# A change to a kernel

A Trainium2 kernel in Tile for eight cores. Each change is traced through the code before it is run; then its result is given, and at the end why.

## The inputs

From the reference program:

~~~python
D_MODEL = 1024
BATCH = 1
SEQ = 256
DEPTH = 2
N_A = DEPTH // 2
N_B = DEPTH - N_A
H_A = 16
NOPE_A = 64
ROPE_A = 32
V_A = 64
Q_LORA = 768
KV_LORA = 256
WIDTH_A = H_A * V_A
QBLOCK = 128
H_B = 16
HD_B = 64
WIDTH_B = H_B * HD_B
MOBA_BLOCK = 256
MOBA_TOPK = 3
QCHUNK = 8
THETA = 10000.0
LN_EPS = 1e-5
RMS_EPS = 1e-6
ALPHA = (2 * DEPTH) ** 0.25
BETA = (8 * DEPTH) ** (-0.25)
kernel_name = "yoco_mla_moba_gated_deepnorm"
_drawn_inputs = setup_float32
def setup_float32(seed: int = 0) -> dict:
    key = jax.random.key(0)
    ks = jax.random.split(key, 14)
    def nrm(k, shape, fan_in, scale=1.0):
        return jax.random.normal(k, shape, jnp.float32) * (scale * fan_in ** -0.5)
    x = jax.random.normal(ks[0], (BATCH, SEQ, D_MODEL), jnp.float32)
    mla_w_in = nrm(ks[1], (N_A, D_MODEL, Q_LORA + KV_LORA + ROPE_A + WIDTH_A), D_MODEL)
    mla_q_norm = 1.0 + 0.02 * jax.random.normal(ks[2], (N_A, Q_LORA), jnp.float32)
    mla_kv_norm = 1.0 + 0.02 * jax.random.normal(ks[3], (N_A, KV_LORA), jnp.float32)
    mla_w_uq = nrm(ks[4], (N_A, Q_LORA, H_A * (NOPE_A + ROPE_A)), Q_LORA)
    mla_w_ukv = nrm(ks[5], (N_A, KV_LORA, H_A * (NOPE_A + V_A)), KV_LORA)
    mla_w_o = nrm(ks[6], (N_A, WIDTH_A, D_MODEL), WIDTH_A, BETA)
    moba_w_kv = nrm(ks[7], (D_MODEL, 2 * WIDTH_B), D_MODEL)
    moba_w_in = nrm(ks[8], (N_B, D_MODEL, 2 * WIDTH_B), D_MODEL)
    moba_w_o = nrm(ks[9], (N_B, WIDTH_B, D_MODEL), WIDTH_B, BETA)
    ln_g = 1.0 + 0.02 * jax.random.normal(ks[10], (DEPTH, D_MODEL), jnp.float32)
    ln_b = 0.02 * jax.random.normal(ks[11], (DEPTH, D_MODEL), jnp.float32)
    return {"x": x, "mla_w_in": mla_w_in, "mla_q_norm": mla_q_norm, "mla_kv_norm": mla_kv_norm,
            "mla_w_uq": mla_w_uq, "mla_w_ukv": mla_w_ukv, "mla_w_o": mla_w_o,
            "moba_w_kv": moba_w_kv, "moba_w_in": moba_w_in, "moba_w_o": moba_w_o,
            "ln_g": ln_g, "ln_b": ln_b}
def setup_float32(seed=0):
    import zlib
    import numpy as np
    out = dict(_drawn_inputs(seed))
    spreads = {}
    factors = {'mla_q_norm': 8.0, 'mla_kv_norm': 8.0}
    for name, (base, spread) in spreads.items():
        noise = np.random.default_rng([zlib.crc32(name.encode()), seed]).standard_normal(out[name].shape)
        drawn = base * np.exp(spread * noise) if base else spread * noise
        out[name] = __import__('jax').numpy.asarray(drawn.astype(out[name].dtype))
    for name, factor in factors.items():
        out[name] = (out[name] * factor).astype(out[name].dtype)
    return out
def setup_inputs():
    return {k: jnp.asarray(v).astype(jnp.bfloat16) for k, v in setup_float32(0).items()}
~~~

## The kernel

This version passes the check below.

~~~python
import numpy as np
import ml_dtypes
import concourse.bass as bass
from concourse import mybir
BF = mybir.dt.bfloat16
F16 = mybir.dt.float16
F32 = mybir.dt.float32
AF = mybir.ActivationFunctionType
ALU = mybir.AluOpType
AX = mybir.AxisListType
ALPHA = 4.0 ** 0.25
SCA = 96.0 ** -0.5
G8 = [list(range(8))]
CORES = ("core_a", "core_b", "hbm")
def input_shard_spec():
    return {
        "mla_q_norm": (None, CORES),
        "mla_kv_norm": (None, CORES),
        "mla_w_uq": (None, None, CORES),
        "mla_w_ukv": (None, None, CORES),
        "mla_w_o": (None, None, CORES),
    }
def _tables():
    def rope(dim):
        inv = (10000.0 ** (-np.arange(0, dim, 2, dtype=np.float64) / dim))
        ang = np.arange(256, dtype=np.float64)[:, None] * inv[None, :]
        ang = np.concatenate([ang, ang], -1)
        return np.cos(ang).T, np.sin(ang).T
    ca, sa = rope(32)
    cb, sb = rope(64)
    p = np.arange(128)
    csum = np.where((p[:, None] < 64) & (p[:, None] % 32 == p[None, :] % 32), 1.0, 0.0)
    cA = np.ascontiguousarray(np.concatenate([np.concatenate([ca, sa, ca, sa], 0), csum], 1).astype(np.float16))
    perm = np.zeros((128, 128))
    for h in range(2):
        for j in range(64):
            o = h * 64 + j
            if j < 32:
                perm[h * 64 + j + 32, o] = -1.0
            else:
                perm[h * 64 + j - 32, o] = 1.0
    blk = np.where((p[:, None] % 32) == (p[None, :] % 32), 1.0 / 1024.0, 0.0)
    cB = np.concatenate([perm, blk, np.concatenate([cb, cb], 0), np.concatenate([sb, sb], 0)], 1)
    cB = np.ascontiguousarray(cB.astype(ml_dtypes.bfloat16))
    sel = np.zeros((16, 130), ml_dtypes.bfloat16)
    sel[1::2, 0:128] = 1.0
    sel[0::2, 128] = 1.0
    sel[1::2, 129] = 1.0
    im = np.concatenate([np.eye(128), np.where(p[:, None] > p[None, :], -1e30, 0.0)], 1)
    return cA, cB, sel, im.astype(ml_dtypes.bfloat16)
def kernel(tc, ins, outs):
    nc = tc.nc
    PE, ACT, DVE, POOL, SP = nc.tensor, nc.scalar, nc.vector, nc.gpsimd, nc.sync
    E = mybir.EngineType
    cA_np, cB_np, sel_np, im_np = _tables()
    im_d = nc.inline_tensor(im_np, name="ident_mask")
    cA_d = nc.inline_tensor(cA_np, name="ropetab_a")
    cB_d = nc.inline_tensor(cB_np, name="const_b")
    sel_d = nc.inline_tensor(sel_np, name="sel_c")
    w_in = ins["mla_w_in"][0]
    kp = "(k p) n -> p k n"
    pk = "(p k) n -> p k n"
    with tc.sbuf_pool(name="sb", bufs=1) as sb, tc.psum_pool(name="ps", bufs=6) as ps, \
            tc.psum_pool(name="pd", bufs=1) as pdp, tc.psum_pool(name="po", bufs=1) as pop, \
            tc.manual_schedule(engines={E.PE, E.Activation, E.DVE, E.SP}):
        def S(name, shape, dt=BF):
            return sb.tile(shape, dt, name=name)
        def PS(name, shape, dt=F32):
            return ps.tile(shape, dt, name=name, tag="ps")
        x = S("x", [128, 2, 1024])
        im = S("im", [128, 2, 128])
        SP.dma_start(out=x[:, 0], in_=ins["x"][0][0:128, :])
        ACT.dma_start(out=im[:], in_=im_d[:].rearrange("p (a b) -> p a b", a=2))
        ACT.dma_start(out=x[:, 1], in_=ins["x"][0][128:256, :])
        pid = SP.partition_id()
        ident, mask = im[:, 0], im[:, 1]
        ACT.preload_act_table_set("natural_log_exp_and_others")
        wc = S("wc", [128, 8, 128])
        SP.dma_start(out=wc[:, :, 96:128], in_=w_in[:, bass.ds(pid * 32 + 768, 32)].rearrange(kp, p=128))
        for i in range(2):
            SP.dma_start(out=wc[:, 4 * i:4 * i + 4, 0:96],
                         in_=w_in[i * 512:(i + 1) * 512, bass.ds(pid * 96, 96)].rearrange(kp, p=128))
        gcol = S("gcol", [128, 1])
        ACT.dma_start(out=gcol[0:96], in_=ins["mla_q_norm"][0:1].rearrange("o n -> n o"))
        ACT.dma_start(out=gcol[96:128], in_=ins["mla_kv_norm"][0:1].rearrange("o n -> n o"))
        wkr = S("wkr", [128, 8, 4, 32])
        SP.dma_start(out=wkr[:, :, 0], in_=w_in[:, 1024:1056].rearrange(kp, p=128))
        wukv = S("wukv", [128, 2, 256])
        SP.dma_start(out=wukv[:], in_=ins["mla_w_ukv"][0].rearrange(pk, p=128))
        wuq = S("wuq", [128, 6, 192])
        SP.dma_start(out=wuq[:], in_=ins["mla_w_uq"][0].rearrange(pk, p=128))
        cAt = S("cA", [128, 384], F16)
        SP.dma_start(out=cAt[:], in_=cA_d[:])
        cA, csum = cAt[:, 0:256], cAt[:, 256:384]
        sel = S("sel", [16, 130])
        SP.dma_start(out=sel[:], in_=sel_d[:])
        dz = S("dz", [128, 512])
        DVE.memset(dz[:, 0:256], 0.0)
        ones = S("ones", [128, 128])
        sel2 = S("sel2", [128, 2])
        epsr = S("epsr", [128, 2], F32)
        bg = S("bg", [128, 8, 33])
        CC = S("CC", [128, 2, 33])
        DVE.memset(dz[:, 256:512], 0.0)
        DVE.memset(ones[:], 1.0)
        DVE.memset(epsr[:, 0:1], 1e-6)
        DVE.memset(epsr[:, 1:2], 1e-5)
        DVE.memset(sel2[:], 0.0)
        DVE.memset(sel2[0:96, 0:1], 1.0)
        DVE.memset(sel2[96:128, 1:2], 1.0)
        DVE.memset(bg[:], 0.0)
        DVE.memset(CC[:], 0.0)
        pidv = DVE.partition_id()
        pd = pdp.tile([128, 512], F32, name="pdummy")
        pob = pop.tile([128, 256], F32, name="pO")
        def warm(n, cols=512):
            for _ in range(n):
                PE.matmul(pd[:, 0:cols], dz[:, 0:128], dz[:, 0:cols], start=True, stop=True)
        warm(12, 256)
        xT = S("xT", [128, 8, 256])
        for t in range(2):
            for h in range(2):
                pt = PS("ptx", [128, 4, 128], BF)
                for k in range(4):
                    PE.transpose(pt[:, k], x[:, t, (4 * h + k) * 128:(4 * h + k + 1) * 128], ident)
                (DVE.tensor_copy if h == 0 else ACT.copy)(xT[:, 4 * h:4 * h + 4, t * 128:(t + 1) * 128], pt[:])
        pc = PS("pc", [128, 256])
        for k in range(8):
            PE.matmul(pc[:], wc[:, k], xT[:, k], start=k == 0, stop=k == 7)
        cT = S("cT", [128, 256], F16)
        DVE.tensor_scalar(cT[:], pc[:], gcol[:], None, op0=ALU.mult)
        cg = S("cg", [128, 8, 256], F16)
        def gather(dst, pieces, kind, stream):
            with tc.collective(replica_groups=G8, shared_outs=[dst], sems=1, stream=stream) as cc:
                (r,) = cc.sems
                inc = 0
                for d, s_, pat in pieces:
                    inc += cc.remote_dma_broadcast_einops(d, s_, remote_sem=r, **{kind: pat[0]}, sizes=pat[1])
                cc.wait_inc(r, inc, acquire=[dst])
                return cc.last_trigger
        AG = ("R p f -> S p R f", None)
        A2A = ("R p S f -> S p R f", None)
        tr1 = gather(cg[:], [(cg[:, 0:6], cT[0:96], ("R (a b) f -> S (R a) b f", dict(a=16, b=6))),
                             (cg[:, 6:8], cT[96:128], ("R (a b) f -> S (R a) b f", dict(a=16, b=2)))], "repeat", "e1")
        def gate_on(d, trig):
            tc.add_manual_dep(
                d.ins, trig.ins.name,
                mybir.DependencyInfo(mybir.DependencyClass.Sync, mybir.DependencyReason.DATA),
                reason="after send",
            )
        warm(2)
        sq = S("sq", [128, 256])
        ACT.activation(sq[:], pc[:], AF.Square)
        pss = PS("pss", [2, 256])
        PE.matmul(pss[:], sel2[:], sq[:], start=True, stop=True)
        ssl = S("ssl", [2, 2, 256])
        ACT.copy(ssl[:, 0], pss[:])
        DVE.tensor_copy(wkr[:, :, 1, 16:32], wkr[:, :, 0, 0:16])
        DVE.tensor_scalar(wkr[:, :, 1, 0:16], wkr[:, :, 0, 16:32], -1.0, None, op0=ALU.mult)
        DVE.tensor_copy(wkr[:, :, 2:4], wkr[:, :, 0:2])
        wukv_h = wukv[:].rearrange("p k (h a) -> p k h a", h=2)
        wkn = S("wkn", [128, 2, 128])
        wv = S("wv", [128, 2, 128])
        DVE.tensor_copy(wkn[:].rearrange("p k (h a) -> p k h a", h=2), wukv_h[:, :, :, 0:64])
        DVE.tensor_copy(wv[:].rearrange("p k (h a) -> p k h a", h=2), wukv_h[:, :, :, 64:128])
        ssl_lo = DVE.tensor_tensor(ssl[:, 1], pss[:], ssl[:, 0], op=ALU.subtract)
        ssg = S("ssg", [16, 2, 256])
        gather(ssg[:], [(ssg[:], ssl[:], ("R p a f -> S (R p) a f", None))], "repeat", "e1s")
        wgt = S("wgt", [128, 8, 128])
        d = SP.dma_start(out=wgt[:], in_=w_in[:, bass.ds(pid * 128 + 1056, 128)].rearrange(kp, p=128))
        gate_on(d, ssl_lo)
        vec = S("vec", [17, 128])
        SP.dma_start(out=vec[0:8], in_=ins["ln_g"][0].rearrange("(k p) -> k p", p=128))
        SP.dma_start(out=vec[8:16], in_=ins["ln_b"][0].rearrange("(k p) -> k p", p=128))
        SP.dma_start(out=vec[16:17], in_=ins["ln_g"][0:1, bass.ds(pid * 128, 128)])
        wo = S("wo", [128, 8, 128])
        SP.dma_start(out=wo[:], in_=ins["mla_w_o"][0].rearrange(pk, p=128))
        wB = S("wB", [128, 8, 4, 128])
        def load_wb(i):
            nm, base = (("kv", 0), ("in", 0), ("in", 1024), ("kv", 1024))[i]
            src = ins["moba_w_kv"] if nm == "kv" else ins["moba_w_in"][0]
            return SP.dma_start(out=wB[:, :, i], in_=src[:, bass.ds(pid * 128 + base, 128)].rearrange(kp, p=128))
        for i in range(3):
            load_wb(i)
        cB = S("cB", [128, 768])
        perm, blk = cB[:, 0:128], cB[:, 128:256]
        cosB, sinB = cB[:, 256:512], cB[:, 512:768]
        pkr = PS("pkr", [128, 256])
        for k in range(8):
            PE.matmul(pkr[:], wkr[:, k].rearrange("p a b -> p (a b)"), xT[:, k], start=k == 0, stop=k == 7)
        wq = S("wq", [128, 6, 2, 128])
        wuq_h = wuq[:].rearrange("p k (h a) -> p k h a", h=2)
        wqr = wq[:, :, 1].rearrange("p k (h a) -> p k h a", h=2)
        DVE.tensor_copy(wq[:, :, 0].rearrange("p k (h a) -> p k h a", h=2), wuq_h[:, :, :, 0:64])
        DVE.tensor_copy(wqr[:, :, :, 0:32], wuq_h[:, :, :, 64:96])
        DVE.tensor_copy(wqr[:, :, :, 48:64], wuq_h[:, :, :, 64:80])
        DVE.tensor_scalar(wqr[:, :, :, 32:48], wuq_h[:, :, :, 80:96], -1.0, None, op0=ALU.mult)
        kt = S("kt", [128, 256], F16)
        kR = S("kR", [128, 256], F16)
        DVE.tensor_tensor(kt[:], pkr[:], cA, op=ALU.mult)
        pK = PS("pK", [128, 256])
        for k in range(2):
            PE.matmul(pK[:], wkn[:, k], cg[:, 6 + k], start=k == 0, stop=k == 1)
        pmk = PS("pmk", [128, 260])
        for a in range(2):
            PE.matmul(pmk[:, 0:256], sel[:, 0:128], ssg[:, a], start=a == 0, stop=a == 1)
        for t in range(2):
            for a in range(2):
                PE.matmul(pmk[:, 256 + 2 * t:258 + 2 * t], ssg[:, a, t * 128:(t + 1) * 128], sel[:, 128:130], start=a == 0,
                          stop=a == 1)
        pks = PS("pks", [128, 256])
        PE.matmul(pks[:], csum, kt[:], start=True, stop=True)
        ACT.copy(kR[:], pks[:])
        pqn = PS("pqn", [128, 256])
        for k in range(6):
            PE.matmul(pqn[:], wq[:, k, 0], cg[:, k], start=k == 0, stop=k == 5)
        pqr = PS("pqr", [128, 256])
        for k in range(6):
            PE.matmul(pqr[:], wq[:, k, 1], cg[:, k], start=k == 0, stop=k == 5)
        pV = PS("pV", [128, 2, 128])
        for t in range(2):
            for k in range(2):
                PE.matmul(pV[:, t], cg[:, 6 + k, t * 128:(t + 1) * 128], wv[:, k], start=k == 0, stop=k == 1)
        rkv = S("rkv", [128, 256], F32)
        ACT.activation(rkv[:], pmk[:, 0:256], AF.Ln, bias=epsr[:, 0:1], scale=1.0 / 256)
        ACT.activation(rkv[:], rkv[:], AF.Exp, scale=-0.5)
        qn = S("qn", [128, 256], F16)
        qr = S("qr", [128, 256], F16)
        kn = S("kn", [128, 256], F16)
        ACT.activation(qn[:], pqn[:], AF.Copy, scale=SCA)
        rc = S("rc", [128, 2, 2], F32)
        for a, n in ((0, 768), (1, 256)):
            ACT.activation(rc[:, :, a], pmk[:, 256:260].rearrange("p (t a) -> p t a", t=2)[:, :, a], AF.Ln,
                           bias=epsr[:, 0:1], scale=1.0 / n)
        ACT.activation(rc[:], rc[:], AF.Exp, scale=-0.5)
        DVE.tensor_tensor(kn[:], pK[:], rkv[:], op=ALU.mult)
        nrc = S("nrc", [128, 2, 2], F32)
        DVE.scalar_tensor_tensor(qr[:], pqr[:], SCA, cA, op0=ALU.mult, op1=ALU.mult)
        DVE.tensor_scalar(nrc[:], rc[:], -1.0, None, op0=ALU.mult)
        vA = S("vA", [128, 2, 128])
        for t in range(2):
            ACT.activation(vA[:, t], pV[:, t], AF.Copy, scale=rc[:, t, 1:2])
        class Attn:
            def __init__(self, nm, pairs, v, gate, out, scales, mid):
                blks = [(1, 0), (1, 1), (0, 0), (0, 1)]
                L = {0: 128, 1: 256}
                pS = {th: PS(f"{nm}S{th[0]}{th[1]}", [128, 256]) for th in blks}
                neg = S(nm + "neg", [128, 2, 2], F32)
                junk = S(nm + "junk", [128, 4, 256])
                P = S(nm + "P", [128, 2, 384])
                sm = S(nm + "sm", [128, 2, 2], F32)
                PT = S(nm + "PTs", [128, 6, 128])
                def p_of(t, h):
                    return P[:, h, 128:384] if t else P[:, h, 0:128]
                for t, h in blks:
                    PE.matmul(pS[t, h][:, t * 128:(t + 1) * 128], mask, ident, start=True, stop=False, skip_group_check=True)
                for i, (q, k) in enumerate(pairs):
                    for t, h in blks:
                        hs = slice(h * 64, (h + 1) * 64)
                        PE.matmul(pS[t, h][:, 0:L[t]], q[hs, t * 128:(t + 1) * 128], k[hs, 0:L[t]], start=False,
                                  stop=i == len(pairs) - 1, skip_group_check=True)
                mid("S")
                for t, h in blks:
                    if scales is None:
                        DVE.tensor_reduce(neg[:, t, h:h + 1], pS[t, h][:, 0:L[t]], axis=AX.X, op=ALU.max, negate=True)
                    else:
                        DVE.tensor_scalar(junk[:, 2 * t + h, 0:L[t]], pS[t, h][:, 0:L[t]], scales[t][1], None, op0=ALU.mult,
                                          op1=ALU.min, accum_out=neg[:, t, h:h + 1])
                mid("red")
                for t, h in blks:
                    ACT.activation(p_of(t, h), pS[t, h][:, 0:L[t]], AF.Exp, bias=neg[:, t, h:h + 1],
                                   scale=scales[t][0] if scales is not None else 1.0, accum_out=sm[:, t, h:h + 1])
                    if (t, h) == (1, 1):
                        mid("exp1")
                mid("exp")
                pO = pob
                pT1 = [PS(nm + f"PT1{h}", [128, 2, 128], BF) for h in range(2)]
                for h in range(2):
                    DVE.reciprocal(sm[:, 1, h:h + 1], sm[:, 1, h:h + 1])
                    DVE.tensor_scalar(p_of(1, h), p_of(1, h), sm[:, 1, h:h + 1], None, op0=ALU.mult)
                    for j in range(2):
                        PE.transpose(pT1[h][:, j], p_of(1, h)[:, j * 128:(j + 1) * 128], ident)
                    warm(2)
                DVE.tensor_copy(PT[:, 2:4], pT1[0][:])
                mid("n1")
                DVE.tensor_copy(PT[:, 4:6], pT1[1][:])
                DVE.reciprocal(sm[:, 0], sm[:, 0])
                for h in range(2):
                    DVE.tensor_scalar(p_of(0, h), p_of(0, h), sm[:, 0, h:h + 1], None, op0=ALU.mult)
                mid("n0")
                pT0 = PS(nm + "PT0", [128, 2, 128], BF)
                def pv(t):
                    b0 = 2 if t else 0
                    for h in range(2):
                        for j in range(t + 1):
                            PE.matmul(pO[h * 64:(h + 1) * 64, t * 128:(t + 1) * 128], v[:, j, h * 64:(h + 1) * 64],
                                      PT[:, b0 + h * (t + 1) + j], start=j == 0, stop=j == t, skip_group_check=True)
                pv(1)
                for h in range(2):
                    PE.transpose(pT0[:, h], p_of(0, h), ident)
                warm(1)
                ACT.copy(PT[:, 0:2], pT0[:])
                pv(0)
                mid("end")
                for t in (1, 0):
                    c = slice(t * 128, (t + 1) * 128)
                    self.last = DVE.tensor_tensor(out[:, c], pO[:, c], gate[:, c], op=ALU.mult)
        class Silu:
            def __init__(self, nm):
                self.nm = nm
                self.e = S(nm + "_e", [128, 256], F32)
                self.out = S(nm, [128, 256], F32)
            def a(self, g_ap):
                self.g = g_ap
                ACT.activation(self.e[:], self.g, AF.Exp, scale=-1.0)
            def b(self):
                DVE.tensor_scalar(self.e[:], self.e[:], 2.0 ** 62, None, op0=ALU.min)
            def c(self):
                ACT.activation(self.e[:], self.e[:], AF.Ln, bias=1.0)
            def d(self):
                ACT.activation(self.e[:], self.e[:], AF.Exp, scale=-1.0)
            def e_(self):
                DVE.tensor_tensor(self.out[:], self.e[:], self.g, op=ALU.mult)
        sA = Silu("sgA")
        def midA(i):
            if i == "S":
                p_gate = PS("pg", [128, 256])
                for k in range(8):
                    PE.matmul(p_gate[:], wgt[:, k], xT[:, k], start=k == 0, stop=k == 7)
                sA.g = p_gate[:]
                warm(5)
            elif i == "exp1":
                sA.a(sA.g)
            elif i == "exp":
                pass
            elif i == "n1":
                sA.b()
                sA.c()
                sA.d()
            elif i == "n0":
                sA.e_()
            elif i == "end":
                warm(4)
        oA = S("oA", [128, 256])
        atA = Attn("A", [(qn, kn), (qr, kR)], vA, sA.out, oA, [(rc[:, t, 0:1], nrc[:, t, 0:1]) for t in range(2)], midA)
        og = S("og", [128, 8, 256])
        tr2 = gather(og[:], [(og[:], oA[:], ("R (a b) f -> S (R a) b f", dict(a=16, b=8)))], "repeat", "e2")
        gate_on(load_wb(3), atA.last)
        SP.dma_start(out=cB[:], in_=cB_d[:])
        pv = PS("pvec", [128, 18], BF)
        PE.transpose(pv[:, 0:17], vec[:], im[0:17, 0, 0:17])
        vcol = S("vcol", [128, 17], F32)
        DVE.tensor_copy(vcol[:], pv[:, 0:17])
        DVE.tensor_copy(bg[:, :, 0], vcol[:, 8:16])
        DVE.tensor_copy(bg[:, :, 32], vcol[:, 0:8])
        xa = S("xa", [128, 2, 256], F32)
        DVE.tensor_scalar(xa[:, 0], xT[:, bass.ds(pidv, 1), :].rearrange("p o f -> p (o f)"), ALPHA, None, op0=ALU.mult)
        DVE.tensor_scalar(xa[:, 1], xa[:, 0], vcol[:, 16:17], None, op0=ALU.mult)
        pbw = PS("pbw", [33, 384])
        for k in range(8):
            PE.matmul(pbw[:], bg[:, k], wB[:, k, 0:3].rearrange("p a b -> p (a b)"), start=k == 0, stop=k == 7)
        bw = S("bw", [33, 4, 128])
        ACT.copy(bw[:, 0:3], pbw[:].rearrange("p (a b) -> p a b", a=3))
        py = PS("py", [128, 256])
        for k in range(8):
            PE.matmul(py[:], wo[:, k], og[:, k], start=k == 0, stop=k == 7)
        zg = S("zg", [128, 256])
        DVE.scalar_tensor_tensor(zg[:], py[:], vcol[:, 16:17], xa[:, 1], op0=ALU.mult, op1=ALU.add)
        zG = S("zG", [128, 8, 256])
        tr3 = gather(zG[:], [(zG[:], zg[:], AG)], "repeat", "e3")
        zb = S("zb", [128, 2, 256])
        DVE.tensor_tensor(zb[:, 0], py[:], xa[:, 0], op=ALU.add)
        ACT.activation(zb[:, 1], zb[:, 0], AF.Square)
        warm(3)
        pst = PS("pst", [128, 2, 2])
        for i in range(2):
            for t in range(2):
                PE.matmul(pst[:, i, t:t + 1], zb[:, i, t * 128:(t + 1) * 128], ones[:, 0:1], start=True, stop=True)
        stl = S("stl", [128, 4], F32)
        stl_i = DVE.tensor_copy(stl[:], pst[:].rearrange("p a b -> p (a b)"))
        st = S("st", [128, 8, 4], F32)
        gather(st[:], [(st[:], stl[:], AG)], "repeat", "e3s")
        zr = S("zr", [128, 8, 32])
        gather(zr[:], [(zr[:], zb[:, 0].rearrange("p (s f) -> p s f", s=8), A2A)], "rearrange", "e3r")
        tabs = S("tabs", [128, 4, 256])
        wo2 = S("wo2", [128, 8, 1024])
        for i in range(4):
            d = SP.dma_start(out=wo2[:, 2 * i:2 * i + 2], in_=ins["moba_w_o"][0][i * 256:(i + 1) * 256].rearrange(kp, p=128))
            if i == 0:
                gate_on(d, stl_i)
                for j, (nm, l) in enumerate((("ln_g", 0), ("ln_b", 0), ("ln_g", 1), ("ln_b", 1))):
                    SP.dma_start(out=tabs[:, j],
                                 in_=ins[nm][l].rearrange("(g c) -> g c", g=4).unsqueeze(1).to_broadcast([4, 32, 256]))
        pG = [PS(f"pB{i}", [128, 256]) for i in range(2)]
        def proj(i, p, ks=range(8)):
            for k in ks:
                PE.matmul(p[:], wB[:, k, i], zG[:, k], start=k == 0, stop=False, skip_group_check=True)
        pbv = PS("pbv", [33, 128])
        for k in range(8):
            PE.matmul(pbv[:], bg[:, k], wB[:, k, 3], start=k == 0, stop=k == 7)
        ACT.copy(bw[:, 3], pbv[:])
        warm(3)
        proj(0, pG[0])
        s4 = S("s4", [128, 2, 2], F32)
        DVE.tensor_reduce(s4[:].rearrange("p a b -> p (a b)"), st[:].rearrange("p r f -> p f r"), axis=AX.X, op=ALU.add)
        mv = S("mv", [128, 2, 2], F32)
        DVE.scalar_tensor_tensor(mv[:, 0], s4[:, 0], -1.0 / 1024 ** 2, s4[:, 0], op0=ALU.mult, op1=ALU.mult)
        DVE.scalar_tensor_tensor(mv[:, 1], s4[:, 1], 1.0 / 1024, mv[:, 0], op0=ALU.mult, op1=ALU.add)
        DVE.tensor_scalar(CC[:, :, 32], s4[:, 0], -1.0 / 1024, None, op0=ALU.mult)
        ACT.activation(mv[:, 1], mv[:, 1], AF.Ln, bias=epsr[:, 1:2])
        ACT.activation(CC[:, :, 0], mv[:, 1], AF.Exp, scale=0.5)
        rcB = S("rcB", [128, 2], F32)
        ACT.activation(rcB[:], mv[:, 1], AF.Exp, scale=-0.5)
        prows = PS("prows", [33, 256], BF)
        for t in range(2):
            PE.transpose(prows[:, t * 128:(t + 1) * 128], CC[:, t], ident)
        rbb = S("rbb", [128, 2, 128])
        DVE.tensor_copy(rbb[:], rcB[:].unsqueeze(2).to_broadcast([128, 2, 128]))
        rows = S("rows", [33, 256])
        DVE.tensor_copy(rows[:], prows[:])
        kq = S("kq", [128, 2, 256])
        raw = S("raw", [128, 2, 256])
        t1 = S("t1", [128, 2, 256])
        t2 = S("t2", [128, 2, 256])
        cr = S("cr", [128, 2, 256])
        rB = S("rB", [128, 256])
        prs = []
        def add_rows(i, p):
            PE.matmul(p[:], bw[:, i], rows[:], start=False, stop=True, skip_group_check=True)
        def rotate(i):
            prs.append(PS("prot", [128, 256]))
            PE.matmul(prs[i][:], perm, raw[:, i], start=True, stop=True)
        def rope(i, part):
            if part == 0:
                DVE.tensor_tensor(t1[:, i], raw[:, i], cr[:, 0], op=ALU.mult)
            else:
                DVE.tensor_tensor(t2[:, i], prs[i][:], cr[:, 1], op=ALU.mult)
                DVE.tensor_tensor(kq[:, i], t1[:, i], t2[:, i], op=ALU.add)
        proj(1, pG[1], range(0, 3))
        prB = PS("prB", [128, 256])
        for t in range(2):
            PE.matmul(prB[:, t * 128:(t + 1) * 128], rbb[:, t], ident, start=True, stop=True)
        proj(1, pG[1], range(3, 5))
        add_rows(0, pG[0])
        proj(1, pG[1], range(5, 8))
        add_rows(1, pG[1])
        for i in range(2):
            ACT.activation(raw[:, i], pG[i][:], AF.Copy, scale=0.125 if i == 1 else 1.0)
        DVE.tensor_tensor(cr[:, 0], cosB, prB[:], op=ALU.mult)
        DVE.tensor_tensor(cr[:, 1], sinB, prB[:], op=ALU.mult)
        ACT.copy(rB[:], prB[:])
        pGg = PS("pB2", [128, 256])
        proj(2, pGg, range(0, 2))
        rotate(0)
        proj(2, pGg, range(2, 6))
        rotate(1)
        proj(2, pGg, range(6, 8))
        add_rows(2, pGg)
        pzr = PS("pzr", [128, 256])
        for r in range(8):
            g = r // 2
            PE.matmul(pzr[g * 32:(g + 1) * 32, (r % 2) * 128:(r % 2 + 1) * 128], zr[:, r], ident, start=True, stop=True,
                      skip_group_check=True)
        pVB = PS("pVB", [128, 2, 128])
        def proj_v(t):
            for k in range(8):
                PE.matmul(pVB[:, t], zG[:, k, t * 128:(t + 1) * 128], wB[:, k, 3], start=k == 0 and t == 0, stop=False,
                          skip_group_check=True)
            PE.matmul(pVB[:, t], rows[:, t * 128:(t + 1) * 128], bw[:, 3], start=False, stop=True, skip_group_check=True)
        proj_v(0)
        rope(0, 0)
        DVE.tensor_tensor(t2[:, 0], prs[0][:], cr[:, 1], op=ALU.mult)
        rope(1, 0)
        DVE.tensor_tensor(kq[:, 0], t1[:, 0], t2[:, 0], op=ALU.add)
        rope(1, 1)
        gB = S("gB", [128, 256], F32)
        DVE.tensor_tensor(gB[:], pGg[:], rB[:], op=ALU.mult)
        sB = Silu("sgB")
        junk = S("junk", [128, 256], F32)
        zc = S("zc", [128, 256], F32)
        sst1 = S("sst1", [128, 2], F32)
        ACT.activation(zc[:], pzr[:], AF.Copy, accum_out=sst1[:, 0:1])
        vB = S("vB", [128, 2, 128])
        sB.a(gB[:])
        blkf = S("blkf", [128, 128], F32)
        POOL.tensor_copy(blkf[:], blk)
        tabf = S("tabf", [128, 2, 256], F32)
        POOL.tensor_scalar(tabf[:], tabs[:, 0:2], ALPHA, 1.0, op0=ALU.mult, op1=ALU.mult)
        class RowNorm:
            def __init__(self, nm, src, sst, g_tab, b_tab, out):
                self.a = nm, src, sst, g_tab, b_tab, out
                self.m = S(nm + "m", [128, 4], F32)
            def mm(self):
                self.pm = PS(self.a[0] + "pm", [128, 2])
                PE.matmul(self.pm[:], blkf[:], self.a[2][:], start=True, stop=True)
            def stat1(self):
                m, pm = self.m, self.pm
                DVE.tensor_scalar(m[:, 2:3], pm[:, 0:1], pm[:, 0:1], 1e-5, op0=ALU.mult, op1=ALU.subtract)
                DVE.tensor_copy(m[:, 0:2], pm[:])
            def stat2(self):
                m = self.m
                ACT.activation(m[:, 2:3], m[:, 2:3], AF.Ln, bias=m[:, 1:2], scale=-1.0)
                ACT.activation(m[:, 3:4], m[:, 2:3], AF.Exp, scale=-0.5)
            def apply(self):
                nm, src, sst, g_tab, b_tab, out = self.a
                u = S(nm + "u", [128, 256], F32)
                DVE.scalar_tensor_tensor(u[:], src, self.m[:, 0:1], g_tab, op0=ALU.subtract, op1=ALU.mult)
                DVE.scalar_tensor_tensor(out, u[:], self.m[:, 3:4], b_tab, op0=ALU.mult, op1=ALU.add)
        x1a = S("x1a", [128, 256], F32)
        n1 = RowNorm("r1", zc[:], sst1, tabf[:, 0], tabf[:, 1], x1a[:])
        def midB(i):
            if i == "S":
                proj_v(1)
                warm(3)
            elif i == "red":
                sB.b()
            elif i == "exp1":
                for t in range(2):
                    ACT.activation(vB[:, t], pVB[:, t], AF.Copy, scale=rcB[:, t:t + 1])
            elif i == "exp":
                sB.c()
                sB.d()
                ACT.activation(junk[:], zc[:], AF.Square, accum_out=sst1[:, 1:2])
            elif i == "n0":
                sB.e_()
            elif i == "end":
                n1.mm()
        oB = S("oB", [128, 256])
        Attn("B", [(kq[:, 1], kq[:, 0])], vB, sB.out, oB, None, midB)
        o2 = S("o2", [128, 8, 32])
        gather(o2[:], [(o2[:], oB[:].rearrange("p (s f) -> p s f", s=8), A2A)], "rearrange", "e4")
        n1.stat1()
        n1.stat2()
        n1.apply()
        warm(4)
        py2 = PS("py2", [128, 256])
        for k in range(8):
            for g in range(4):
                PE.matmul(py2[g * 32:(g + 1) * 32], o2[:, k], wo2[:, k, g * 256:(g + 1) * 256], start=k == 0, stop=k == 7,
                          skip_group_check=True)
        z2 = S("z2", [128, 256], F32)
        sst2 = S("sst2", [128, 2], F32)
        DVE.scalar_tensor_tensor(z2[:], py2[:], 1.0, x1a[:], op0=ALU.mult, op1=ALU.add, accum_out=sst2[:, 0:1])
        ACT.activation(junk[:], z2[:], AF.Square, accum_out=sst2[:, 1:2])
        ob = S("ob", [128, 256])
        n2 = RowNorm("r2", z2[:], sst2, tabs[:, 2], tabs[:, 3], ob[:])
        n2.mm()
        n2.stat1()
        n2.stat2()
        n2.apply()
        fin = S("fin", [128, 8, 256])
        gather(fin[:], [(fin[:], ob[:], AG)], "repeat", "e5")
        dst = outs[0][0].rearrange("(r t) (g c) -> g t r c", r=8, g=4)
        for g in range(4):
            (SP if g % 2 else ACT).dma_start(out=dst[g], in_=fin[g * 32:(g + 1) * 32])
~~~

## The check

Each version is built for the chip and then run in the instruction-level simulator with its race detector on. The run must end, and the outputs must be finite and agree with the reference within bounds. A version can fail by a data race, a semaphore race, a deadlock, NaN or inf, wrong values, a read of memory that it has not written, or a refusal by the build. The simulator fills memory that was never written with NaN and refuses most reads of bytes that still belong to an earlier tile. Tile gives a tile its slot at its first write; tiles of one tag take their slots in the order in which the code first writes them, while other ready work may be reordered; a deadlock over slots is found when the kernel is built. The race detector takes semaphore waits and drains, with what follows from them, as order. Queue order serves between TensorE's matmuls and transposes, except in the row-tile case below; on another engine it does not order a compute instruction's write after an earlier compute instruction's read, whatever the distance. It also counts as data races, when nothing orders them, two engines on one PSUM bank and 32-partition quadrant, reads included; two matmuls from different row tiles of one tiling mode into one bank and quadrant; and two Pool instructions in which different Q7 cores both read or both write the same 16 partitions, the cores being counted from each operand's start partition. A wait on an engine's compute instruction covers its earlier compute instructions. Most reads of SBUF or PSUM bytes last written under another tensor's name are refused, padding included.

## Change 1, to the kernel above

~~~diff
--- before.py
+++ after.py
@@ -2,6 +2,8 @@
 import ml_dtypes
 import concourse.bass as bass
 from concourse import mybir
+from concourse.kernels.custom_comms.operand import get_peer_info
+from concourse.libnrt import ArmIdentity
 BF = mybir.dt.bfloat16
 F16 = mybir.dt.float16
 F32 = mybir.dt.float32
@@ -549,7 +551,18 @@
         n2.stat2()
         n2.apply()
         fin = S("fin", [128, 8, 256])
-        gather(fin[:], [(fin[:], ob[:], AG)], "repeat", "e5")
+        arms = [ArmIdentity(k, n=128) for k in range(128)]
+        by_logical = {a.logical: a.pa for a in arms}
+        with tc.collective(replica_groups=G8, shared_outs=[fin[:]], sems=1, stream="e5") as cc:
+            (r5,) = cc.sems
+            for arm in tc.SwitchCoreId([E.Pool], n=128):
+                rank = arm.logical % 8
+                base = arm.logical - rank
+                to = get_peer_info(arm.pa, by_logical[base])
+                cc.remote_dma(fin[:, rank], ob[:], remote_sem=r5, pid=to.peer_pid, routing_id=to.peer_routing_id, dma_engine_mask=to.peer_dma_mask)
+                if rank == 0:
+                    inc = sum(bin(get_peer_info(by_logical[base + q], arm.pa).peer_dma_mask).count("1") for q in range(8))
+                    cc.wait_inc(r5, inc, acquire=[fin[:]])
         dst = outs[0][0].rearrange("(r t) (g c) -> g t r c", r=8, g=4)
         for g in range(4):
             (SP if g % 2 else ACT).dma_start(out=dst[g], in_=fin[g * 32:(g + 1) * 32])
~~~

### Trace

1. The diff, hunk by hunk.
- Imports: `get_peer_info` and `ArmIdentity` are added. No buffer is touched.
- Tail: `gather(fin[:], [(fin[:], ob[:], AG)], "repeat", "e5")` goes away. In its place come 128 `ArmIdentity` objects, a map `by_logical`, one `tc.collective` on stream `e5` with one semaphore `r5`, and a `tc.SwitchCoreId([E.Pool], n=128)` holding one `remote_dma` per arm. Only the arm with `rank == 0` has a `wait_inc`. The buffers are `fin` [128, 8, 256] bf16 and `ob` [128, 256] bf16. The `dst` view and the four final DMAs stay. No pool tag, PSUM bank or tile shape changes.

2. The arm arithmetic. `rank = arm.logical % 8` and `base = arm.logical - rank`.
- Logical 0 gives rank 0, base 0. Logical 1 gives rank 1, base 0. Logical 4 gives rank 4, base 0. Logical 7 gives rank 7, base 0.
- Logical 64 gives rank 0, base 64. Logical 127 gives rank 7, base 120.
- The largest lookup is `base + q` = 120 + 7 = 127, which lies inside `by_logical` if the 128 logical numbers are 0 to 127. The printed lines do not show the inside of `ArmIdentity`, so that mapping is taken as its names state it.

3. Shapes and operands of the send. `fin[:, rank]` is [128, 256] bf16, 512 bytes per partition at offset 512 * rank. `ob[:]` is [128, 256] bf16. They match in shape and dtype, both lie in SBUF, and no PSUM operand enters a DMA. Rank 0 fills bytes 0 to 511, rank 4 fills 2048 to 2559, rank 7 fills 3584 to 4095. The eight slices are disjoint and cover all 4096 bytes per partition. No two senders overlap.

4. Is `ob` ready before the send? `n2.apply()` ends with `DVE.scalar_tensor_tensor(out, u[:], self.m[:, 3:4], b_tab, ...)`, whose `out` is `ob[:]`. The send names `ob[:]` as its source, so the traced read after write gives the wait. It is the same tile under the same name. Closed for the source.

5. Who receives? Each arm calls `to = get_peer_info(arm.pa, by_logical[base])`. With base 0, the arms of logical 0 to 7 all name logical 0 as the peer. The trips by hand:
- arm 0: writes `fin[:, 0]` on logical 0.
- arm 1: writes `fin[:, 1]` on logical 0.
- arm 4: writes `fin[:, 4]` on logical 0.
- arm 7: writes `fin[:, 7]` on logical 0.
No arm names logical 1 to 7 as a destination. The old pattern `AG = ("R p f -> S p R f", None)` carried a destination axis `S` on top of the source axis `R`, so every core received all eight pieces. The new code keeps the source axis and drops the destination axis.

6. The semaphore on rank 0. Could the wait expect a wrong count? The expected sum takes, for q = 0 to 7, the bit count of `get_peer_info(by_logical[base + q], arm.pa).peer_dma_mask`. On rank 0, `arm.pa` equals `by_logical[base]`. Sender q uses `dma_engine_mask=to.peer_dma_mask` from `get_peer_info(by_logical[base + q], by_logical[base])`. These are the same calls with the same arguments, q = 0 included, so the sum counts the engines of all eight sends.
Whether one engine posts one increment is not printed for `remote_dma`. For local DMAs the Trainium skill says, in its account of why a DMA increments its semaphore by 16, that each participating engine posts a +1 after its data. A count by engines fits that, and nothing printed contradicts it. An intermediate value shows no particular bytes as landed, but the full sum does.

7. A semaphore race on `r5`? One collective owns it, one wait uses it, and that wait asks for the full sum of all eight sends. A subset cannot meet it. On ranks 1 to 7 nothing increments `r5` and nothing waits on it, so these cores do not hang on that semaphore. Suspicions of a race or a hang in this wait close here, apart from hidden handshakes of the builder.

8. What do ranks 1 to 7 do after the switch? The remaining lines are outside the `for arm` loop and outside any test of rank:
`dst = outs[0][0].rearrange("(r t) (g c) -> g t r c", r=8, g=4)`
`(SP if g % 2 else ACT).dma_start(out=dst[g], in_=fin[g * 32:(g + 1) * 32])`
Every core runs g = 0 to 3. g = 0 is on ACT from partitions 0 to 31, g = 1 on SP from 32 to 63, g = 2 on ACT from 64 to 95, g = 3 on SP from 96 to 127. Each reads 32 partitions of 8 * 256 elements.

9. Who wrote `fin` on rank 1 before this read? Candidates: a local engine, a local DMA, or a remote write. `fin = S("fin", [128, 8, 256])` is followed by no memset and no copy. The only writers are the `remote_dma` calls, and by step 5 none of them has rank 1 as destination. Even rank 1's own piece goes to rank 0. So all 4096 bytes per partition of `fin` on ranks 1 to 7 are unwritten when the four DMAs read them.

10. Could the bytes have been written under another name? `S` calls `sb.tile(shape, dt, name=name)` in a pool with `bufs=1`, each name standing for its own slot, and the pool closes only at the end of the kernel. `fin` therefore takes fresh bytes, which the simulator holds as NaN. The refusal of a stale read under another tile's name does not come first on this reading.

11. Does the unwritten read reach an output? `dst[g]` is a view of `outs[0]` on that core. Over g = 0 to 3 it covers all 256 rows and 1024 columns, so ranks 1 to 7 copy NaN over their whole output. `input_shard_spec` is the only sharding printed, and no line limits the result to one core. The check asks for finite outputs. If only rank 0's output were compared, that core would hold correct data; the printed lines give no sign of it, and the NaN would still pass through a DMA on seven cores.

12. Rank 0's read order. `cc.wait_inc(r5, inc, acquire=[fin[:]])` in its arm makes `fin` an acquired output, and the final DMAs read it afterwards. Incoming remote writes cannot meet an older reader, since `fin` has none. No local race is found there.

13. Remaining places. The Pool arms use no PSUM operand. The earlier Pool compute is `POOL.tensor_copy(blkf[:], blk)` and `POOL.tensor_scalar(tabf[:], ...)`, on other tiles. Whether the builder objects to a wait standing in one arm only is not printed and is left out of the verdict.

14. Weighing. The fault met on every schedule is step 9: seven of eight cores store an unwritten `fin`. Deadlock and semaphore race have no support in the count of step 6, and the data of rank 0 is complete. The underlying error is a read of unwritten memory; because the simulator represents such memory as NaN and the bytes go straight to the outputs, it is expected to show as non-finite values. A direct report of the unwritten read is the close alternative.

Verdict before the run: it produces NaN or inf (chance of passing: 8 in 100).

### Result

The version read memory that it had not written, or went out of bounds.

~~~text
concourse.bass_interp.WorkerFailure: Worker process crashed during simulation: 2 (exit code 1), 3 (exit code 1), 4 (exit code 1), 5 (exit code 1), 6 (exit code 1), 7 (exit code 1), 8 (exit code 1)
Worker 2 raised RuntimeError: Attempt to read data for sbuf tensor fin_740 (id: 98) accessed memory that's uninitialized
(The other workers' errors are in this exception's `raised`, and on stderr.)
~~~

## Trying a fix

Step 9 found this. Workers 2 to 8 are ranks 1 to 7; worker 2's unwritten `fin_740` is rank 1's `fin`, never a destination. The repair sends each piece to all eight cores of the group and declares every receiver's count.

~~~diff
--- before.py
+++ after.py
@@ -559,9 +559,9 @@
                 rank = arm.logical % 8
                 base = arm.logical - rank
-                to = get_peer_info(arm.pa, by_logical[base])
-                cc.remote_dma(fin[:, rank], ob[:], remote_sem=r5, pid=to.peer_pid, routing_id=to.peer_routing_id, dma_engine_mask=to.peer_dma_mask)
-                if rank == 0:
-                    inc = sum(bin(get_peer_info(by_logical[base + q], arm.pa).peer_dma_mask).count("1") for q in range(8))
-                    cc.wait_inc(r5, inc, acquire=[fin[:]])
+                for dest in range(8):
+                    to = get_peer_info(arm.pa, by_logical[base + dest])
+                    cc.remote_dma(fin[:, rank], ob[:], remote_sem=r5, pid=to.peer_pid, routing_id=to.peer_routing_id, dma_engine_mask=to.peer_dma_mask)
+                inc = sum(bin(get_peer_info(by_logical[base + q], arm.pa).peer_dma_mask).count("1") for q in range(8))
+                cc.wait_inc(r5, inc, acquire=[fin[:]])
         dst = outs[0][0].rearrange("(r t) (g c) -> g t r c", r=8, g=4)
         for g in range(4):
~~~

Each core now receives slices 0 to 7 from eight senders, so `fin` is fully written before the four final DMAs, which wait for `r5`. The count uses the same sender and receiver pairs as the sends. The risks are the increments per engine, arms whose totals differ although the join pads them, and eight sends in each of 128 arms. Space for tiles is unchanged, so passing is likely. Chance of passing: 77 in 100.

The patched version passed the check.

The run confirms that every core's `fin` is written before the final stores and that the declared count is met; the patched version was not run on a chip. The patch cures the fault and keeps the hand-written arms, but gives up the single destination: each core sends eight times. "Workers 2 to 8 are ranks 1 to 7" is only likely, since the message does not number ranks. The run does not show whether seven cores needed the full data.

## Why change 1 failed

The rule is the check's own: most reads of bytes that the version has not written are refused, this one of `fin` included. In the unchanged kernel the `AG` gather, with its destination axis `S`, filled every core's copy of `fin` before the four stores, which stand outside any arm. On a chip (not run), the failing version would store arbitrary stale bytes on seven cores, while rank 0 gets all eight slices.

The trace in hindsight. Steps 5 and 9 hold and decide the case. Step 14 erred in how it shows: "expected to show as non-finite values"; the read itself was refused, which it had named only as the close alternative. Step 11 likewise: "ranks 1 to 7 copy NaN over their whole output"; the refused read ends the simulation on those cores first. Step 7 is false in "nothing increments `r5` and nothing waits on it": nothing is sent to those cores, but the join pads their arms to the largest announced total, and their reads of `fin` wait for it. Its conclusion that they do not hang stands. The doubt of step 6 about increments per engine is settled by the patched version, whose counts are formed the same way and are met. The doubt of step 13 is settled by the rule that arms may announce different totals; the patched version announces a count in every arm and does not test it.

To carry over. When a broadcast to every core is replaced by sends to fewer cores, list for every core who writes the destination buffer before each read that this core still makes. Reads outside the per-core arms are made by all cores.
